# A change to a kernel

A Trainium2 kernel in Tile for eight cores. Each change is traced through the code before it is run; then its result is given, and at the end why.

## The inputs

From the reference program:

~~~python
D_MODEL = 1024
BATCH = 1
SEQ = 1024
DEPTH = 1
HEAD_DIM = 64
NSA_HEADS = 8
NSA_KV_HEADS = 2
SWA_HEADS = 8
SWA_KV_HEADS = 2
CMP_BLOCK = 32
CMP_STRIDE = 16
CMP_HIDDEN = 256
SLC_BLOCK = 64
N_SELECT = 16
NSA_WINDOW = 512
SWA_WINDOW = 128
Q_BLOCK = 128
RMS_EPS = 1e-6
NEG = -1e30
BIG = 1e30
NSA_WIDTH = NSA_HEADS * HEAD_DIM
SWA_WIDTH = SWA_HEADS * HEAD_DIM
KV_NSA = NSA_KV_HEADS * HEAD_DIM
KV_SWA = SWA_KV_HEADS * HEAD_DIM
SPLIT_SIZES = (NSA_WIDTH, 2 * KV_NSA, 2 * KV_NSA, 2 * KV_NSA, 3 * NSA_HEADS, NSA_WIDTH,
               SWA_WIDTH, 2 * KV_SWA, SWA_WIDTH, 2 * D_MODEL)
D_IN = sum(SPLIT_SIZES)
kernel_name = 'hybrid_nsa_swa_sink_gated_block'
_drawn_inputs = setup_float32
def setup_float32(seed: int = 0) -> dict:
    key = jax.random.key(0)
    ks = jax.random.split(key, 20)
    D, L, dh = D_MODEL, DEPTH, HEAD_DIM
    nrm = lambda k, shape, fan: jax.random.normal(k, shape, jnp.float32) * (fan ** -0.5)
    return {
        'x': jax.random.normal(ks[0], (BATCH, SEQ, D), jnp.float32),
        'c': jax.random.normal(ks[1], (BATCH, D), jnp.float32),
        'w_ada': nrm(ks[2], (L, D, 3 * D), D) * 0.5,
        'b_ada': 0.01 * jax.random.normal(ks[3], (L, 3 * D), jnp.float32),
        'g_pre': 1.0 + 0.05 * jax.random.normal(ks[4], (L, D), jnp.float32),
        'g_post': 1.0 + 0.05 * jax.random.normal(ks[5], (L, D), jnp.float32),
        'w_in': nrm(ks[6], (L, D, D_IN), D),
        'pe_cmp_k': 0.02 * jax.random.normal(ks[7], (L, CMP_BLOCK, dh), jnp.float32),
        'pe_cmp_v': 0.02 * jax.random.normal(ks[8], (L, CMP_BLOCK, dh), jnp.float32),
        'w_cmp_k1': nrm(ks[9], (L, CMP_BLOCK * dh, CMP_HIDDEN), CMP_BLOCK * dh),
        'w_cmp_k2': nrm(ks[10], (L, CMP_HIDDEN, dh), CMP_HIDDEN),
        'w_cmp_v1': nrm(ks[11], (L, CMP_BLOCK * dh, CMP_HIDDEN), CMP_BLOCK * dh),
        'w_cmp_v2': nrm(ks[12], (L, CMP_HIDDEN, dh), CMP_HIDDEN),
        'w_o_nsa': nrm(ks[13], (L, NSA_WIDTH, D), NSA_WIDTH),
        'w_o_swa': nrm(ks[14], (L, SWA_WIDTH, D), SWA_WIDTH),
        'w_out': nrm(ks[15], (L, D, D), D),
        'sinks': jax.random.normal(ks[16], (L, SWA_HEADS), jnp.float32),
    }
def setup_float32(seed=0):
    import zlib
    import numpy as np
    out = dict(_drawn_inputs(seed))
    spreads = {}
    factors = {'b_ada': 4.259, 'pe_cmp_k': 64.0, 'pe_cmp_v': 8.0}
    for name, (base, spread) in spreads.items():
        noise = np.random.default_rng([zlib.crc32(name.encode()), seed]).standard_normal(out[name].shape)
        drawn = base * np.exp(spread * noise) if base else spread * noise
        out[name] = __import__('jax').numpy.asarray(drawn.astype(out[name].dtype))
    for name, factor in factors.items():
        out[name] = (out[name] * factor).astype(out[name].dtype)
    return out
def setup_inputs():
    return {k: jnp.asarray(v).astype(jnp.bfloat16) for k, v in setup_float32(0).items()}
~~~

## The kernel

This version passes the check below.

~~~python
import functools
import ml_dtypes
import numpy as np
import concourse.bass as bass
from concourse import mybir
from concourse.kernels.custom_comms.operand import DstId
from concourse.libnrt import get_dma_mask_from_physical, logical_to_physical_core_id
BF = mybir.dt.bfloat16
F32 = mybir.dt.float32
ACT = mybir.ActivationFunctionType
ALU = mybir.AluOpType
AX = mybir.AxisListType
N = 8
S = 1024
D = 1024
P = 128
DH = 64
NCB = 63
NEG = -1e30
EPS = 1e-6
KA = 100
SINK = 64
def input_shard_spec():
    ax = ("core_a", "core_b", "hbm")
    return {
        "x": (None, "hbm", None),
        "w_cmp_k1": (None, None, ("core_b", "hbm")),
        "w_cmp_v1": (None, None, ("core_b", "hbm")),
    }
def _const_tables():
    i = np.arange(P)
    ident = np.eye(P)
    q, k = i[:, None], i[None, :]
    diag_s = np.where(k > q, NEG, 0.0)
    far_s = np.where(k <= q, NEG, 0.0)
    qpos = np.arange(S)
    end = 16 * np.arange(NCB) + 31
    cm = np.where(qpos[:, None] >= end[None, :], 0.0, NEG)
    cm_s = cm.reshape(8, P, NCB).transpose(1, 0, 2).reshape(P, 8 * NCB)
    ones = np.ones((P, P))
    run = np.concatenate([far_s, np.zeros((P, 3 * P)), diag_s], 1)
    c1 = np.concatenate([ident, 32.0 * ident, ones, run, far_s, diag_s, cm_s], 1)
    cm_t = np.full((P, S), NEG)
    cm_t[:NCB] = cm.T
    cm_t[SINK] = 0.0
    return c1.astype(ml_dtypes.bfloat16), cm_t.astype(ml_dtypes.bfloat16)
def _aug_tables():
    t = np.zeros((8, 5, KA - 64, S), np.float64)
    j = np.arange(S)
    end = 16 * np.arange(64) + 31
    for h in range(8):
        sl = 2.0 ** (-(h + 1))
        t[h, 0, 32] = 1.0
        t[h, 0, 33] = 1.0
        t[h, 0, 34] = -sl * (j // 128) * 128
        t[h, 0, 35] = -sl * (j % 128)
        for kind, row in ((1, 0), (2, 1), (3, 3)):
            t[h, kind, row] = 1.0
            t[h, kind, 32] = sl * (j // 128) * 128
            t[h, kind, 33] = sl * (j % 128)
            t[h, kind, 34] = 1.0
            t[h, kind, 35] = 1.0
        t[h, 4, 2, :64] = 1.0
        t[h, 4, 32, :64] = sl * (end // 128) * 128
        t[h, 4, 33, :64] = sl * (end % 128)
        t[h, 4, 34, :64] = 1.0
        t[h, 4, 35, :64] = 1.0
        t[h, 4, 3, SINK] = 1.0
    return t.astype(ml_dtypes.bfloat16)
@functools.cache
def _phys(node, logical):
    return logical_to_physical_core_id(logical, node, trn_type="TRN2")
def _chip(arm):
    r = arm.logical % N
    base = arm.logical - r
    return r, [_phys(arm.node_id_4, base + t) for t in range(N)], int(arm) % 128
def _masks(me, cores, per):
    order = sorted(range(len(cores)), key=lambda t: bin(get_dma_mask_from_physical(me, cores[t])).count("1"))
    taken, out = 0, [0] * len(cores)
    for t in order:
        free = get_dma_mask_from_physical(me, cores[t]) & ~taken
        mine = [e for e in range(16) if free >> e & 1][:per]
        assert len(mine) == per
        out[t] = sum(1 << e for e in mine)
        taken |= out[t]
    return out
def kernel(tc, ins, outs):
    nc = tc.nc
    out = outs[0]
    w_in = ins["w_in"]
    c1_np, cmt_np = _const_tables()
    c1_d = nc.inline_tensor(c1_np, name="tab_c1")
    cmt_d = nc.inline_tensor(cmt_np, name="tab_cmt")
    aug_d = nc.inline_tensor(_aug_tables(), name="tab_aug")
    ET = mybir.EngineType
    with tc.sbuf_pool(name="sb", bufs=1) as sb, tc.sbuf_pool(name="wk", bufs=2) as wk, tc.psum_pool(
        name="ps", bufs=6
    ) as psA, tc.psum_pool(name="pso", bufs=2) as psO:
        def T(name, shape, dt=BF):
            return sb.tile(shape, dt, name=name)
        def bank():
            return psA.tile([P, 512], F32, name="bank", tag="bank")
        def tileO():
            return psO.tile([P, 512], F32, name="op", tag="op")
        xn_mine = T("xn_mine", [P, 4, 8, P])
        xn_all = T("xn_all", [P, 8, 8, P])
        mod_mine = T("mod_mine", [P, 2], F32)
        mod_all = T("mod_all", [P, 8, 2], F32)
        gate_mine = T("gate_mine", [P, 1], F32)
        gate_all = T("gate_all", [P, 8, 1], F32)
        kraw = T("kraw", [P, S])
        ka = {b: T("ka_" + b, [P, S]) for b in ("s", "w", "b")}
        va = {b: T("va_" + b, [P, 8, 65]) for b in ("s", "w", "b")}
        gi_mine = T("gi_mine", [P, 8, 4], F32)
        gi = T("gi", [P, 8, 4], F32)
        hid_mine = T("hid_mine", [P, 64])
        hid = T("hid", [P, 2, 128])
        rec_a = T("rec_a", [P, 2, 4, 64])
        rec_b = T("rec_b", [P, 2, 4, 64])
        rec_o = T("rec_o", [P, 2, 8, 512])
        shared = [xn_all[:], mod_all[:], gate_all[:], gi[:], kraw[:], hid[:], rec_a[:], rec_b[:], rec_o[:]]
        shared += [ka[b][0:64, :] for b in ka] + [va[b][:] for b in va]
        def row_of(r, ph):
            return (r % 2) * 512 + ph * 256 + (r // 2) * 64
        with tc.collective(replica_groups=[list(range(N))], shared_outs=shared, sems=14) as cc, tc.manual_schedule(
            engines={ET.SP, ET.PE}
        ):
            e0, e1, eg, e2, e5, _ = cc.sems[:6]
            e3 = [cc.sems[5], cc.sems[12]]
            loc4 = cc.sems[13]
            e4 = cc.sems[6:10]
            loc = cc.sems[10]
            eb = cc.sems[11]
            def transfer(arm, phys, mask, sem, pieces):
                to = DstId(rid=arm.pa.rid, pnc=phys % N)
                return bass.RemoteDMATransfer(
                    dma_engine_mask=mask,
                    pieces=[
                        ([src], [bass.Dst(dst, rid=to.rid, pnc=to.pnc, write_sem=sem.sem)]) for src, dst in pieces
                    ],
                )
            def exchange(build, local=None):
                for arm in tc.SwitchCoreId([ET.Pool], n=512):
                    r, cores, me = _chip(arm)
                    tr = build(arm, r, cores, me)
                    if tr:
                        cc.remote_dma_fused(tr, local_sem=local)
            x_h = T("x_h", [P, 4, D])
            xv = ins["x"][0].rearrange("(t p) d -> p t d", p=P)
            cT = T("cT", [P, 8])
            bT = T("bT", [P, 3])
            gpre = T("gpre", [P, 8])
            epsd = T("epsd", [P, 2], F32)
            nc.vector.memset(epsd[:, 0:1], EPS * D)
            nc.vector.memset(epsd[:, 1:2], EPS)
            warm = T("warm", [P, 1], F32)
            c1 = T("c1", list(c1_np.shape))
            w_ada = T("w_ada", [P, 8, 384])
            wav = ins["w_ada"][0].rearrange("(k p) c -> p k c", p=P)
            nc.sync.dma_start(out=x_h[:, 0:1, :], in_=xv[:, 0:1, :])
            nc.scalar.dma_start(out=c1[:, 0:384], in_=c1_d[:, 0:384])
            nc.scalar.dma_start(out=cT[:], in_=ins["c"][0].rearrange("(k p) -> p k", p=P))
            nc.scalar.activation(out=warm[:], in_=epsd[:, 0:1], func=ACT.Sqrt)
            nc.sync.dma_start(out=x_h[:, 1:2, :], in_=xv[:, 1:2, :])
            nc.sync.dma_start(out=x_h[:, 2:4, :], in_=xv[:, 2:4, :])
            pid = nc.sync.partition_id()
            nc.sync.dma_start(out=w_ada[:, :, 0:256], in_=wav[:, :, bass.ds(pid * 256, 256)])
            nc.sync.dma_start(out=bT[:, 0:2], in_=ins["b_ada"][0, bass.ds(pid * 256, 256)].rearrange("(j p) -> p j", p=P))
            ident = c1[:, 0:128]
            ident32 = c1[:, 128:256]
            ones = c1[:, 256:384]
            run_s = c1[:, 384:1024]
            pair_s = c1[:, 1024:1280]
            cm_s = c1[:, 1280 : 1280 + 8 * NCB]
            w_sb = T("w_sb", [P, 8, 384])
            ws = T("ws", [P, 8, 384])
            wv = w_in[0].rearrange("(k p) c -> p k c", p=P)
            def wload(c0, n, col):
                nc.sync.dma_start(out=w_sb[:, :, c0 : c0 + n], in_=wv[:, :, bass.ds(col, n)])
            br = pid % 4
            gr = pid // 4
            kcol = 512 + br * 256 + (br // 3) * 1048 + gr * 64
            wload(0, 64, kcol)
            wload(64, 64, kcol + 128)
            nc.sync.dma_start(out=gpre[:], in_=ins["g_pre"][0].rearrange("(k p) -> p k", p=P))
            vsend = T("vsend", [P, 8, 65])
            vc = T("vc", [P, 130])
            negw = T("negw", [P, 8, 68])
            kc = T("kc", [P, P])
            pm = T("pm", [P, 8, 4, 4], F32)
            nc.gpsimd.memset(vsend[:], 1.0)
            nc.gpsimd.memset(negw[:], 0.0)
            nc.gpsimd.memset(vc[:], 0.0)
            nc.gpsimd.memset(vc[0:NCB, 64:65], 1.0)
            nc.gpsimd.memset(vc[SINK : SINK + 1, 129:130], 1.0)
            nc.gpsimd.memset(kc[0:64, :], 0.0)
            nc.gpsimd.memset(hid_mine[:], 0.0)
            nc.gpsimd.memset(gi_mine[:], 2.0)
            nc.gpsimd.memset(pm[:], 1e29)
            nc.gpsimd.memset(pm[:, :, 2, 0], 0.0)
            def norm(i):
                xt = x_h[:, i, :]
                ss = wk.tile([P, 1], F32, name="ss", bufs=4)
                if i % 2 == 0:
                    junk = wk.tile([P, D], BF, name="junk", bufs=1)
                    nc.scalar.activation(out=junk[:], in_=xt, func=ACT.Square, accum_out=ss[:])
                else:
                    junk2 = wk.tile([P, D], BF, name="junk2", bufs=1)
                    nc.vector.scalar_tensor_tensor(
                        out=junk2[:], in0=xt, scalar=1.0, in1=xt, op0=ALU.mult, op1=ALU.mult, accum_out=ss[:]
                    )
                rs = wk.tile([P, 1], F32, name="rs", bufs=4)
                nc.scalar.activation(out=rs[:], in_=ss[:], func=ACT.Sqrt, bias=epsd[:, 0:1])
                nc.vector.reciprocal(out=rs[:], in_=rs[:])
                dg = wk.tile([P, P], BF, name="dg", bufs=4)
                nc.vector.tensor_scalar(out=dg[:], in0=ident32, scalar1=rs[:], scalar2=None, op0=ALU.mult)
                for h in range(2):
                    tp = bank()
                    for k in range(4):
                        kk = 4 * h + k
                        nc.tensor.matmul(tp[:, k * P : (k + 1) * P], lhsT=x_h[:, i, kk * P : (kk + 1) * P], rhs=dg[:], start=True, stop=True)
                    dst = xn_mine[:, i, 4 * h : 4 * h + 4, :].rearrange("p k r -> p (k r)")
                    if h:
                        nc.scalar.copy(out=dst, in_=tp[:])
                    else:
                        nc.vector.tensor_copy(out=dst, in_=tp[:])
                def send_xn(arm, r, cores, me):
                    pair = [cores[r], cores[r ^ 1]]
                    m = _masks(me, pair, 8)
                    src = xn_mine[:, i].rearrange("p k s -> p (k s)")
                    dst = xn_all[:, (r % 2) * 4 + i].rearrange("p k s -> p (k s)")
                    return [transfer(arm, pair[t], m[t], e0, [(src, dst)]) for t in range(2)]
                exchange(send_xn, loc)
            wm0 = T("wm0", [P, 512])
            nc.vector.memset(wm0[:], 0.0)
            idle = bank()
            for _ in range(10):
                nc.tensor.matmul(idle[:], lhsT=wm0[:, 0:P], rhs=wm0[:], start=True, stop=True)
            norm(0)
            norm(1)
            mps = bank()
            for j in range(2):
                for k in range(8):
                    nc.tensor.matmul(
                        mps[:, j : j + 1], lhsT=w_ada[:, k, j * P : (j + 1) * P], rhs=cT[:, k : k + 1], start=k == 0, stop=k == 7
                    )
            nc.vector.tensor_tensor(out=mod_mine[:], in0=mps[:, 0:2], in1=bT[:, 0:2], op=ALU.add)
            def send_mod(arm, r, cores, me):
                m = _masks(me, cores, 2)
                return [transfer(arm, cores[t], m[t], e1, [(mod_mine[:], mod_all[:, r, :])]) for t in range(N)]
            exchange(send_mod, loc)
            norm(2)
            norm(3)
            idle = bank()
            for _ in range(5):
                nc.tensor.matmul(idle[:], lhsT=ident, rhs=x_h[:, 0, 0:512], start=True, stop=True)
            nc.scalar.activation(out=warm[:], in_=xn_mine[:, 3, 7, 0:1], func=ACT.Tanh)
            nc.vector.tensor_copy(out=w_sb[:, 0, 128:130], in_=xn_mine[:, 3, 3, 126:128])
            nc.scalar.copy(out=w_sb[:, 0, 130:132], in_=xn_mine[:, 3, 7, 126:128])
            wload(128, 64, pid * 64)
            wload(192, 64, pid * 64 + 1816)
            wg = T("wg", [P, 8, 24])
            nc.sync.dma_start(out=wg[:], in_=wv[:, :, 1280:1304])
            pe = T("pe", [32, 128])
            nc.sync.dma_start(out=pe[:, 0:64], in_=ins["pe_cmp_k"][0])
            nc.sync.dma_start(out=pe[:, 64:128], in_=ins["pe_cmp_v"][0])
            w1 = T("w1", [P, 32, 64])
            for kv, name in enumerate(("w_cmp_k1", "w_cmp_v1")):
                nc.sync.dma_start(
                    out=w1[64 * kv : 64 * kv + 64], in_=ins[name][0].rearrange("(t d) c -> d t c", t=32)
                )
            cc.wait_inc(e1, 16, acquire=[mod_all[:]])
            mod = mod_all[:].rearrange("p r j -> p (r j)")
            amul = T("amul", [P, 8], F32)
            nc.vector.scalar_tensor_tensor(out=amul[:], in0=mod[:, 8:16], scalar=1.0, in1=gpre[:], op0=ALU.add, op1=ALU.mult)
            hT = T("hT", [P, 8, P])
            pid_p = nc.gpsimd.partition_id()
            xn_halves = xn_mine[:].rearrange("p (f t) k (h r) -> p f t k h r", f=2, h=2)
            for k in range(8):
                nc.gpsimd.tensor_scalar(
                    out=hT[:, k, :].rearrange("p (f r) -> p f r", f=2),
                    in0=xn_halves[:, :, bass.ds(pid_p // 4, 1), k, bass.ds((pid_p // 2) % 2, 1), :].rearrange(
                        "p f o q r -> p (f o q) r"
                    ),
                    scalar1=amul[:, k : k + 1],
                    scalar2=mod[:, k : k + 1],
                    op0=ALU.mult,
                    op1=ALU.add,
                )
            shf = T("shf", [P, 8])
            nc.vector.tensor_copy(out=shf[:], in_=mod[:, 0:8])
            for k in range(8):
                nc.vector.tensor_scalar(
                    out=ws[:, k, 0:128], in0=w_sb[:, k, 0:128], scalar1=amul[:, k : k + 1], scalar2=None, op0=ALU.mult
                )
            pid_v = nc.vector.partition_id()
            bps = tileO()
            bc = T("bc", [P, 8], F32)
            def bias(j):
                for k in range(8):
                    nc.tensor.matmul(
                        bps[:, j : j + 1], lhsT=w_sb[:, k, j * P : (j + 1) * P], rhs=shf[:, k : k + 1], start=k == 0, stop=k == 7
                    )
            bias(0)
            idle = bank()
            for _ in range(5):
                nc.tensor.matmul(idle[:], lhsT=ident, rhs=x_h[:, 0, 0:512], start=True, stop=True)
            nc.vector.tensor_copy(out=bc[:, 0:1], in_=bps[:, 0:1])
            for k in range(8):
                nc.scalar.mul(out=ws[:, k, 128:256], in_=w_sb[:, k, 128:256], mul=amul[:, k : k + 1])
            cc.wait_inc(e0, 64, acquire=[xn_all[:]])
            def proj(j, h, between=None):
                ps = bank()
                for k in range(8):
                    if k == 4 and between:
                        between()
                    nc.tensor.matmul(
                        ps[:], lhsT=ws[:, k, j * P : (j + 1) * P], rhs=xn_all[:, 4 * h : 4 * h + 4, k, :], start=k == 0, stop=k == 7
                    )
                return ps
            kvT = T("kvT", [P, S])
            def values_of(h):
                vps = psO.tile([P, 4, 64], BF, name="vps", tag="op")
                for t in range(4):
                    nc.tensor.transpose(vps[:, t, :], kvT[64:128, (4 * h + t) * P : (4 * h + t + 1) * P], c1[64:128, 64:128])
                nc.vector.tensor_copy(out=vsend[:, 4 * h : 4 * h + 4, 0:64], in_=vps[:])
                def send_kv(arm, r, cores, me):
                    mates = cores[r - r % 4 : r - r % 4 + 4]
                    m = _masks(me, mates, 4)
                    b = r % 4
                    hs = slice(h * 512, (h + 1) * 512)
                    if b == 0:
                        pieces = [(kvT[:, hs], kraw[:, hs])]
                    else:
                        n = "swb"[b - 1]
                        vs = slice(4 * h, 4 * h + 4)
                        pieces = [
                            (kvT[0:64, hs], ka[n][0:64, hs]),
                            (vsend[:, vs].rearrange("p t c -> p (t c)"), va[n][:, vs].rearrange("p t c -> p (t c)")),
                        ]
                    return [transfer(arm, mates[t], m[t], e2, pieces) for t in range(4)]
                exchange(send_kv, loc)
            def kv_out(h, ps):
                m = h * 512 + (256 if h else 512)
                nc.vector.tensor_scalar(
                    out=kvT[:, h * 512 : m], in0=ps[:, 0 : m - h * 512], scalar1=bc[:, 0:1], scalar2=None, op0=ALU.add
                )
                if h:
                    nc.scalar.activation(out=kvT[:, m : m + 256], in_=ps[:, 256:512], func=ACT.Identity, bias=bc[:, 0:1])
            kv_out(0, proj(0, 0))
            kv_out(1, proj(0, 1, lambda: values_of(0)))
            bias(1)
            nc.vector.tensor_scalar(out=bc[:, 3:4], in0=bps[:, 1:2], scalar1=0.125, scalar2=None, op0=ALU.mult)
            peT = T("peT", [P, 32])
            hps = bank()
            hb = T("hb", [P, 2], F32)
            def hidden(col, n, rhs):
                for t in range(32):
                    for kv in range(2):
                        pr = slice(64 * kv, 64 * kv + 64)
                        nc.tensor.matmul(hps[pr, col : col + n], lhsT=w1[pr, t, :], rhs=rhs(pr, t), start=t == 0, stop=t == 31)
            def positions():
                pps = psO.tile([P, 32], BF, name="pps", tag="op")
                nc.tensor.transpose(pps[:], pe[:], c1[0:32, 0:32])
                nc.vector.tensor_copy(out=peT[:], in_=pps[:])
                hidden(64, 1, lambda pr, t: peT[pr, t : t + 1])
                nc.vector.tensor_copy(out=hb[:, 0:1], in_=hps[:, 64:65])
                nc.vector.tensor_scalar(out=hb[:, 1:2], in0=hps[:, 64:65], scalar1=0.5, scalar2=None, op0=ALU.mult)
            q2 = T("q2", [P, 2, S])
            qa, qb = q2[:, 0, :], q2[:, 1, :]
            for h in range(2):
                hs = slice(h * 512, (h + 1) * 512)
                ps = proj(1, h, None if h else lambda: values_of(1))
                if h == 0:
                    positions()
                nc.vector.tensor_scalar(
                    out=qa[0:64, hs], in0=ps[0:64, :], scalar1=0.125, scalar2=bc[0:64, 3:4], op0=ALU.mult, op1=ALU.add
                )
                nc.scalar.activation(out=qb[0:64, hs], in_=ps[64:128, :], func=ACT.Identity, scale=0.125, bias=bc[64:128, 3:4])
            zs = T("zs", [P, S])
            def z_half(h, between=None):
                ps = proj(2, h, between)
                thz = wk.tile([P, 512], BF, name="thz", bufs=1)
                zl = wk.tile([P, 512], BF, name="zl", bufs=1)
                def finish():
                    nc.scalar.activation(out=thz[:], in_=ps[:], func=ACT.Tanh, scale=0.5, bias=bc[:, 4:5])
                    nc.scalar.activation(out=zl[:], in_=ps[:], func=ACT.Identity, bias=bc[:, 2:3])
                    nc.vector.scalar_tensor_tensor(
                        out=zs[:, h * 512 : (h + 1) * 512], in0=thz[:], scalar=1.0, in1=zl[:], op0=ALU.add, op1=ALU.mult
                    )
                return finish
            wb = {"s": (ka["s"], va["s"], qa), "w": (ka["w"], va["w"], qa), "b": (ka["b"], va["b"], qb)}
            def blocks(b, i):
                lo = {"s": 0, "w": max(0, i - 4), "b": max(0, i - 1)}[b]
                far = {"s": -1, "w": i - 4, "b": i - 1}[b]
                return [(j, "diag" if j == i else "far" if j == far else "") for j in range(lo, i + 1)]
            def row_max_unit(i, unit):
                qs = slice(i * P, (i + 1) * P)
                ps = bank()
                segs = []
                for u, (b, j, m, part) in enumerate(unit):
                    if segs and segs[-1][0] == b:
                        segs[-1][2] += 1
                        segs[-1][4].append(m)
                    else:
                        segs.append([b, u, 1, j, [m], part])
                for b, u0, n, j0, ms, part in segs:
                    kt, _, qt = wb[b]
                    c = slice(u0 * P, (u0 + n) * P)
                    nc.tensor.matmul(ps[:, c], lhsT=qt[0:KA, qs], rhs=kt[0:KA, j0 * P : (j0 + n) * P], start=True, stop=True)
                for b, u0, n, j0, ms, part in segs:
                    c = slice(u0 * P, (u0 + n) * P)
                    res = pm[:, i, "swcb".index(b), part : part + 1]
                    if any(ms):
                        m0 = (j0 - i + 1 if b == "b" else j0 - i + 4) * P
                        nc.vector.tensor_tensor_reduce(
                            out=rmj[:, 0 : n * P],
                            in0=ps[:, c],
                            in1=(pair_s if b == "b" else run_s)[:, m0 : m0 + n * P],
                            scale=-1.0,
                            scalar=1e29,
                            op0=ALU.add,
                            op1=ALU.min,
                            accum_out=res,
                        )
                    else:
                        nc.vector.tensor_reduce(out=res, in_=ps[:, c], axis=AX.X, op=ALU.max, negate=True)
            rmj = T("rmj", [P, 512])
            def row_max_units(i):
                blk = [("b", j, m, 0) for j, m in blocks("b", i)]
                for b in "ws":
                    bl = blocks(b, i)
                    if b == "s" and len(blk) % 4 and len(bl) > 4 - len(blk) % 4 and len(bl) <= 4:
                        blk += [None] * (4 - len(blk) % 4)
                    base = len(blk)
                    parts = [(base + u) // 4 for u in range(len(bl))]
                    for u, (j, m) in enumerate(bl):
                        blk.append((b, j, m, parts[u] - parts[0]))
                res = []
                for u in range(0, len(blk), 4):
                    res.append([x for x in blk[u : u + 4] if x])
                return res
            def put_max(i):
                nc.vector.tensor_reduce(out=negw[:, i, 64:68], in_=pm[:, i], axis=AX.X, op=ALU.min)
                ps = bank()
                nc.tensor.matmul(ps[0:68, 0:128], lhsT=negw[:, i, :], rhs=ident, start=True, stop=True)
                nc.scalar.copy(out=q2[64:68, :, i * P : (i + 1) * P], in_=ps[64:68, 0:128].unsqueeze(1).to_broadcast([4, 2, P]))
            def scores(unit):
                ps = bank()
                for u, (i, b, j, m, _, _) in enumerate(unit):
                    qs = slice(i * P, (i + 1) * P)
                    c = slice(u * P, (u + 1) * P)
                    if b == "c":
                        nc.tensor.matmul(ps[:, c], lhsT=ident, rhs=cmt[:, qs], start=True, stop=False)
                        nc.tensor.matmul(ps[:, c], lhsT=kc[0:KA, :], rhs=qa[0:KA, qs], start=False, stop=True)
                    else:
                        kt, _, qt = wb[b]
                        nc.tensor.matmul(ps[:, c], lhsT=kt[0:KA, j * P : (j + 1) * P], rhs=qt[0:KA, qs], start=True, stop=True)
                w = len(unit) * P
                pt = wk.tile([P, 512], BF, name="pt", bufs=6)
                nc.scalar.activation(out=pt[:, :w], in_=ps[:, :w], func=ACT.Exp)
                for u, (i, b, j, m, _, _) in enumerate(unit):
                    c = slice(u * P, (u + 1) * P)
                    if m == "diag":
                        nc.gpsimd.affine_select(
                            out=pt[:, c], in_=pt[:, c], pattern=[[1, P]], base=0, channel_multiplier=-1, compare_op=ALU.is_ge, fill=0.0
                        )
                    elif m == "far":
                        nc.gpsimd.affine_select(
                            out=pt[:, c], in_=pt[:, c], pattern=[[-1, P]], base=-1, channel_multiplier=1, compare_op=ALU.is_ge, fill=0.0
                        )
                return pt
            ops = {}
            ons = {}
            def values(unit, pt):
                for u, (i, b, j, m, first, last) in enumerate(unit):
                    if i not in ops:
                        ops[i] = tileO()
                    op = ops[i]
                    lhsT = pt[:, u * P : (u + 1) * P]
                    if b == "c":
                        nc.tensor.matmul(op[:, 65:130], lhsT=lhsT, rhs=vc[:, 65:130], start=False, stop=True)
                        nc.tensor.matmul(op[:, 0:65], lhsT=lhsT, rhs=vc[:, 0:65], start=True, stop=True)
                        finish_a(i)
                    else:
                        o0 = {"b": 65, "w": 130, "s": 195}[b]
                        nc.tensor.matmul(
                            op[:, o0 : o0 + 65], lhsT=lhsT, rhs=wb[b][1][:, j, :], start=first, stop=last and b != "b"
                        )
            def finish_a(i):
                o4 = ops[i][:, 0:260].rearrange("p (b c) -> p b c", c=65)
                sm = wk.tile([P, 4], F32, name="sm")
                nc.vector.scalar_tensor_tensor(
                    out=sm[:], in0=o4[:, :, 64], scalar=1e-30, in1=gi[:, i, :], op0=ALU.max, op1=ALU.mult
                )
                rc = wk.tile([P, 4], F32, name="rc")
                nc.vector.reciprocal(out=rc[:], in_=sm[:])
                on = ons[i] = wk.tile([P, 4, 64], BF, name="on")
                nc.vector.tensor_tensor(
                    out=on[:], in0=o4[:, :, 0:64], in1=rc[:].unsqueeze(2).to_broadcast([P, 4, 64]), op=ALU.mult
                )
            ogT = T("ogT", [P, S])
            def finish_b(i):
                qs = slice(i * P, (i + 1) * P)
                on = ons.pop(i)
                ops.pop(i)
                tp = bank()[:, 0:128]
                nc.tensor.matmul(tp[64:128, :], lhsT=on[:, 1, :], rhs=ident, start=True, stop=True)
                for n, b in enumerate((0, 2, 3)):
                    nc.tensor.matmul(tp[0:64, :], lhsT=on[:, b, :], rhs=ident, start=n == 0, stop=n == 2)
                nc.vector.tensor_tensor(out=ogT[:, qs], in0=tp, in1=zs[:, qs], op=ALU.mult)
            def merge(g):
                ps = bank()
                for c in range(4):
                    for k in range(8):
                        nc.tensor.matmul(
                            ps[:, c * P : (c + 1) * P],
                            lhsT=wm[:, k, (4 * g + c) * P : (4 * g + c + 1) * P],
                            rhs=hT[:, k, :],
                            start=k == 0,
                            stop=k == 7,
                        )
                nc.scalar.activation(out=mt_all[:, g].rearrange("p c r -> p (c r)"), in_=ps[:], func=ACT.Tanh, scale=0.5)
            mt_all = T("mt_all", [P, 4, 4, P])
            def gate_row():
                cc.wait_inc(eg, 16, acquire=[gate_all[:]])
                gp = T("gp", [P, 8])
                nc.vector.tensor_tensor(out=gp[:], in0=gate_all[:].rearrange("p r j -> p (r j)"), in1=gpost[:], op=ALU.mult)
                ps = bank()
                for k in range(4):
                    for h in range(2):
                        nc.tensor.matmul(
                            ps[64 * h : 64 * h + 64, k * P : (k + 1) * P],
                            lhsT=gp[:, 4 * h + k : 4 * h + k + 1].to_broadcast([P, 64]),
                            rhs=ident,
                            start=True,
                            stop=True,
                        )
                nc.scalar.copy(out=grow[:], in_=ps[:])
            def row_max(i):
                for u in row_max_units(i):
                    row_max_unit(i, u)
            gpost = T("gpost", [P, 8])
            def aug(dst, kind, n):
                nc.sync.dma_start(out=dst, in_=aug_d[bass.ds(pid, 1), kind, :, :n].rearrange("o r c -> (o r) c"))
            nc.vector.tensor_copy(out=qa[64:KA, 0:2], in_=vsend[64:KA, 7, 62:64])
            nc.vector.tensor_copy(out=w_sb[:, 0, 256:258], in_=vsend[:, 7, 62:64])
            nc.vector.tensor_copy(out=w_sb[:, 0, 320:322], in_=vsend[:, 7, 62:64])
            nc.vector.tensor_copy(out=w_ada[:, 0, 256:258], in_=vsend[:, 7, 62:64])
            sink = T("sink", [P, 1])
            nc.sync.dma_start(out=sink[:], in_=ins["sinks"][0:1, bass.ds(pid, 1)].broadcast_to([P, 1]))
            aug(qa[64:KA], 0, S)
            aug(qb[64:KA], 0, S)
            aug(ka["s"][64:KA], 1, S)
            aug(ka["w"][64:KA], 2, S)
            aug(ka["b"][64:KA], 3, S)
            nc.sync.dma_start(out=c1[:, 384:], in_=c1_d[:, 384:])
            nc.sync.dma_start(out=w_ada[:, :, 256:384], in_=wav[:, :, bass.ds(pid * 128 + 2048, 128)])
            nc.sync.dma_start(out=bT[:, 2:3], in_=ins["b_ada"][0, bass.ds(pid * 128 + 2048, 128)].rearrange("(j p) -> p j", p=P))
            wload(256, 64, pid * 64 + 1304)
            wload(320, 64, pid * 64 + 2584)
            aug(kc[64:KA], 4, P)
            w2 = T("w2", [P, 2, 2, 64])
            nc.sync.dma_start(out=w2[:, 0], in_=ins["w_cmp_k2"][0].rearrange("(c p) d -> p c d", p=P))
            nc.sync.dma_start(out=w2[:, 1], in_=ins["w_cmp_v2"][0].rearrange("(c p) d -> p c d", p=P))
            cmt = T("cmt", [P, S])
            nc.sync.dma_start(out=cmt[:], in_=cmt_d[:, :])
            nc.sync.dma_start(out=gpost[:], in_=ins["g_post"][0].rearrange("(k p) -> p k", p=P))
            nc.sync.dma_start(out=kc[96:97, SINK : SINK + 1], in_=ins["sinks"][0:1, bass.ds(pid, 1)])
            xres = T("xres", [P, 2, 512])
            gps = bank()
            for k in range(8):
                nc.tensor.matmul(gps[:, 0:24], lhsT=hT[:, k, :], rhs=wg[:, k, :], start=k == 0, stop=k == 7)
            gx = T("gx", [P, 24], F32)
            nc.scalar.activation(out=gx[:], in_=gps[:, 0:24], func=ACT.Tanh, scale=0.5)
            nc.vector.tensor_scalar(out=gx[:], in0=gx[:], scalar1=0.25, scalar2=0.25, op0=ALU.mult, op1=ALU.add)
            nc.vector.tensor_scalar(out=gx[:], in0=gx[:], scalar1=1e-30, scalar2=None, op0=ALU.max)
            for c, j in ((0, 0), (2, 2), (3, 1)):
                nc.vector.reciprocal(out=gi_mine[:, :, c], in_=gx[:, 8 * j : 8 * j + 8])
            def send_branch(arm, r, cores, me):
                m = _masks(me, cores, 2)
                res = []
                for t in range(N):
                    pieces = []
                    for ph in range(2):
                        r0 = row_of(r, ph)
                        pieces.append((gi_mine[64 * ph : 64 * ph + 64, t, :], gi[r0 % P : r0 % P + 64, r0 // P, :]))
                    res.append(transfer(arm, cores[t], m[t], eb, pieces))
                return res
            exchange(send_branch, loc)
            grow = T("grow", [P, 512])
            def gate_send():
                mps = bank()
                for k in range(8):
                    nc.tensor.matmul(mps[:, 0:1], lhsT=w_ada[:, k, 256:384], rhs=cT[:, k : k + 1], start=k == 0, stop=k == 7)
                nc.vector.tensor_tensor(out=gate_mine[:], in0=mps[:, 0:1], in1=bT[:, 2:3], op=ALU.add)
                def send_gate(arm, r, cores, me):
                    m = _masks(me, cores, 2)
                    return [transfer(arm, cores[t], m[t], eg, [(gate_mine[:], gate_all[:, r, :])]) for t in range(N)]
                exchange(send_gate, loc)
            nsink = T("nsink", [P, 1], F32)
            nc.vector.tensor_scalar(out=nsink[:], in0=sink[:], scalar1=-1.0, scalar2=None, op0=ALU.mult)
            nc.vector.tensor_scalar(out=pm[:, :, 3, 3], in0=pm[:, :, 3, 3], scalar1=nsink[:], scalar2=None, op0=ALU.min)
            cc.wait_inc(e2, 32, acquire=[kraw[:]] + [ka[b][0:64, :] for b in ka] + [va[b][:] for b in va])
            kr = kraw[:].rearrange("p (b t) -> p b t", t=16)
            hidden(0, NCB, lambda pr, t: kr[pr, t // 16 : t // 16 + NCB, t % 16])
            hth = T("hth", [P, 64], F32)
            hsb = T("hsb", [P, 64], F32)
            nc.scalar.activation(out=hth[:, 0:NCB], in_=hps[:, 0:NCB], func=ACT.Tanh, scale=0.5, bias=hb[:, 1:2])
            nc.vector.tensor_scalar(out=hsb[:, 0:NCB], in0=hps[:, 0:NCB], scalar1=hb[:, 0:1], scalar2=None, op0=ALU.add)
            nc.vector.scalar_tensor_tensor(
                out=hid_mine[:, 0:NCB], in0=hth[:, 0:NCB], scalar=1.0, in1=hsb[:, 0:NCB], op0=ALU.add, op1=ALU.mult
            )
            def send_hid(arm, r, cores, me):
                mates = cores[r - r % 4 : r - r % 4 + 4]
                m = _masks(me, mates, 4)
                b = r % 4
                pieces = [
                    (hid_mine[64 * v : 64 * v + 64], hid[64 * (b % 2) : 64 * (b % 2) + 64, b // 2, 64 * v : 64 * v + 64])
                    for v in range(2)
                ]
                return [transfer(arm, mates[t], m[t], e5, pieces) for t in range(4)]
            exchange(send_hid, loc)
            gate_send()
            cc.wait_inc(
                loc,
                16 * 10,
                acquire_for_writing=[xn_mine[:], mod_mine[:], kvT[:], vsend[:], gate_mine[:], hid_mine[:], gi_mine[:]],
                block_collective=True,
            )
            wm = T("wm", [P, 8, 2 * D])
            woa = T("woa", [P, 4, D])
            wob = T("wob", [P, 4, D])
            wout = T("wout", [P, 8, D])
            xg = ins["x"][0].rearrange("(f g p) c -> g p f c", f=2, g=4)
            nc.vector.tensor_copy(out=wm[:, 0, 0:2], in_=hid_mine[:, 60:62])
            nc.vector.tensor_copy(out=wm[:, 0, 2:3], in_=gate_mine[:])
            for h in range(2):
                nc.sync.dma_start(out=wm[:, :, h * D : (h + 1) * D], in_=wv[:, :, 3096 + h * D : 3096 + (h + 1) * D])
            nc.sync.dma_start(out=woa[:], in_=ins["w_o_nsa"][0].rearrange("(k p) d -> p k d", p=P))
            nc.sync.dma_start(out=wob[:], in_=ins["w_o_swa"][0].rearrange("(k p) d -> p k d", p=P))
            for h in range(2):
                nc.sync.dma_start(
                    out=xres[64 * h : 64 * h + 64],
                    in_=xg[bass.ds(pid // 2, 1), :, :, h * 512 : (h + 1) * 512].rearrange("o p f c -> (o p) f c"),
                )
            nc.sync.dma_start(out=wout[:], in_=ins["w_out"][0].rearrange("(k p) d -> p k d", p=P))
            def finish_cmp():
                cc.wait_inc(e5, 16, acquire=[hid[:]])
                kcp = bank()
                for c in range(2):
                    nc.tensor.matmul(kcp[0:64, 0:NCB], lhsT=w2[:, 0, c, :], rhs=hid[:, c, 0:NCB], start=c == 0, stop=c == 1)
                for c in range(2):
                    nc.tensor.matmul(kcp[0:NCB, 64:128], lhsT=hid[:, c, 64 : 64 + NCB], rhs=w2[:, 1, c, :], start=c == 0, stop=c == 1)
                nc.vector.tensor_scalar(out=kc[0:64, :NCB], in0=kcp[0:64, 0:NCB], scalar1=0.5, scalar2=None, op0=ALU.mult)
                nc.scalar.mul(out=vc[0:NCB, 0:64], in_=kcp[0:NCB, 64:128], mul=0.5)
            def max_cmp():
                cps = bank()
                nc.tensor.matmul(cps[:, 0 : 8 * NCB], lhsT=ident, rhs=cm_s, start=True, stop=False)
                for t in range(8):
                    nc.tensor.matmul(
                        cps[:, t * NCB : (t + 1) * NCB], lhsT=qa[0:KA, t * P : (t + 1) * P], rhs=kc[0:KA, 0:NCB], start=False, stop=t == 7
                    )
                nc.vector.tensor_reduce(
                    out=pm[:, :, 2, 0], in_=cps[:, 0 : 8 * NCB].rearrange("p (t c) -> p t c", t=8), axis=AX.X, op=ALU.max, negate=True
                )
            row_max(0)
            bias(2)
            nc.vector.tensor_copy(out=bc[:, 2:3], in_=bps[:, 2:3])
            nc.vector.tensor_scalar(out=bc[:, 4:5], in0=bps[:, 2:3], scalar1=0.5, scalar2=None, op0=ALU.mult)
            for k in range(8):
                nc.scalar.mul(out=ws[:, k, 256:384], in_=w_sb[:, k, 256:384], mul=amul[:, k : k + 1])
            put_max(0)
            z_done = z_half(0)
            row_max(4)
            z_done()
            mt = mt_all[:].rearrange("p g c r -> p (g c) r")
            yss = T("yss", [P, 2, 2], F32)
            yb0 = T("yb0", [P, 2], F32)
            yrs = T("yrs", [P, 2], F32)
            ysum = T("ysum", [P, 2], F32)
            yg = T("yg", [P, 2, 2, 256])
            fin = T("fin", [P, 2, 2, 256])
            us = [T(f"u{ph}", [P, 8, 64]) for ph in range(2)]
            def output_u(ph, hs=(0, 1)):
                if 0 in hs:
                    cc.wait_inc(e3[ph], 16, acquire=[rec_a[:, ph], rec_b[:, ph]])
                for h in hs:
                    ya, yb = bank(), bank()
                    for dst, w, rec in ((ya, woa, rec_a), (yb, wob, rec_b)):
                        for c in range(4):
                            for k in range(4):
                                nc.tensor.matmul(
                                    dst[:, c * 64 : (c + 1) * 64],
                                    lhsT=w[:, k, (4 * h + c) * P : (4 * h + c + 1) * P],
                                    rhs=rec[:, ph, k, :],
                                    start=k == 0,
                                    stop=k == 3,
                                )
                    t12 = []
                    for n, src in enumerate((ya, yb)):
                        t = wk.tile([P, 4, 64], BF, name=f"t{n}")
                        t12.append(t)
                        nc.vector.scalar_tensor_tensor(
                            out=t[:],
                            in0=mt[:, 8 * n + 4 * h : 8 * n + 4 * h + 4, 64 * ph : 64 * ph + 64],
                            scalar=1.0,
                            in1=src[:, 0:256].rearrange("p (c r) -> p c r", c=4),
                            op0=ALU.add,
                            op1=ALU.mult,
                        )
                    nc.vector.tensor_tensor(out=us[ph][:, 4 * h : 4 * h + 4, :], in0=t12[0][:], in1=t12[1][:], op=ALU.add)
            yos = {}
            def output_y(ph, kk):
                if kk == 0:
                    yos[ph] = [bank() for _ in range(2)]
                yo = yos[ph]
                for n in range(2):
                    for k in range(4 * kk, 4 * kk + 4):
                        for h in range(2):
                            c0 = h * 512 + n * 256
                            nc.tensor.matmul(
                                yo[n][64 * h : 64 * h + 64, 0:256],
                                lhsT=us[ph][:, k, :],
                                rhs=wout[:, k, c0 : c0 + 256],
                                start=k == 0,
                                stop=k == 7,
                            )
            def output_g(ph):
                yo = yos[ph]
                for n in range(2):
                    jk = wk.tile([P, 256], BF, name="jk")
                    nc.scalar.activation(out=jk[:], in_=yo[n][:, 0:256], func=ACT.Square, scale=0.5, accum_out=yss[:, ph, n : n + 1])
                stats(ph)
                for n in range(2):
                    nc.vector.tensor_tensor(out=yg[:, ph, n, :], in0=yo[n][:, 0:256], in1=grow[:, n * 256 : (n + 1) * 256], op=ALU.mult)
            def stats(ph):
                nc.vector.tensor_tensor(out=ysum[:, ph : ph + 1], in0=yss[:, ph, 0:1], in1=yss[:, ph, 1:2], op=ALU.add)
                for h in range(2):
                    nc.vector.tensor_scalar(
                        out=yb0[64 * h : 64 * h + 64, ph : ph + 1],
                        in0=ysum[64 - 64 * h : 128 - 64 * h, ph : ph + 1],
                        scalar1=4.0 / D,
                        scalar2=4.0 * EPS,
                        op0=ALU.mult,
                        op1=ALU.add,
                    )
            def output_fin(ph):
                nc.scalar.activation(out=yrs[:, ph : ph + 1], in_=ysum[:, ph : ph + 1], func=ACT.Sqrt, bias=yb0[:, ph : ph + 1], scale=4.0 / D)
                nc.vector.reciprocal(out=yrs[:, ph : ph + 1], in_=yrs[:, ph : ph + 1])
                for n in range(2):
                    sl = slice(n * 256, (n + 1) * 256)
                    nc.vector.scalar_tensor_tensor(
                        out=fin[:, ph, n, :], in0=yg[:, ph, n, :], scalar=yrs[:, ph : ph + 1], in1=xres[:, ph, sl], op0=ALU.mult, op1=ALU.add
                    )
                    def send_out(arm, r, cores, me):
                        m = _masks(me, [cores[0]], 8)[0]
                        return [transfer(arm, cores[0], m, e4[2 * ph + n], [(fin[:, ph, n, :], rec_o[:, ph, r, sl])])]
                    exchange(send_out, loc4)
            def store(ph):
                rows = out[0].rearrange("(e f g p) c -> f p g e c", e=2, f=2, g=4)[ph]
                for arm in tc.SwitchCoreId([ET.Pool, ET.SP], n=512):
                    r, cores, me = _chip(arm)
                    if r == 0:
                        for n in range(2):
                            cc.wait_inc(e4[2 * ph + n], 64, acquire=[rec_o[:, ph, :, n * 256 : (n + 1) * 256]])
                        for h in range(2):
                            for e in range(2):
                                nc.sync.dma_start(
                                    out=rows[:, :, e, h * 512 : (h + 1) * 512],
                                    in_=rec_o[64 * h : 64 * h + 64, ph].rearrange("p (g e) c -> p e g c", e=2)[:, e],
                                )
            def send_o(ph):
                def build(arm, r, cores, me):
                    m = _masks(me, cores, 2)
                    pr = slice(64 * (r % 2), 64 * (r % 2) + 64)
                    res = []
                    for t in range(N):
                        rows = slice(row_of(t, ph), row_of(t, ph) + 64)
                        pieces = [(ogT[0:64, rows], rec_a[pr, ph, r // 2, :]), (ogT[64:128, rows], rec_b[pr, ph, r // 2, :])]
                        res.append(transfer(arm, cores[t], m[t], e3[ph], pieces))
                    return res
                exchange(build)
            SEQ = [0, 4, 1, 5, 2, 6, 3, 7]
            POS = {i: n for n, i in enumerate(SEQ)}
            LAG = 2
            pending = []
            due = {}
            step = 0
            def drain(keep):
                while len(pending) > keep:
                    unit, pt = pending.pop(0)
                    for x in [x for x in due if due[x] <= step or any(POS[x] == POS[y[0]] - 2 for y in unit)]:
                        del due[x]
                        finish_b(x)
                        if POS[x] == 3:
                            send_o(0)
                    values(unit, pt)
                    for x in unit:
                        if x[1] == "c":
                            due[x[0]] = step + 3
            for pos, i in enumerate(SEQ):
                blk = [(SEQ[pos - 1], "c", 0, "", True, True)] if pos > 1 and pos != 4 else []
                for b in "wsb":
                    bl = blocks(b, i)
                    blk += [(i, b, j, m, u == 0, u == len(bl) - 1) for u, (j, m) in enumerate(bl)]
                if pos in (1, 3, 7):
                    blk.append((0 if pos == 1 else i, "c", 0, "", True, True))
                units = [blk[u : u + 4] for u in range(0, len(blk), 4)]
                nxt = [SEQ[x] for x in ([2], [3, 4])[pos]] if pos < 2 else SEQ[pos + 3 : pos + 4]
                ahead = [(x, u) for x in nxt for u in row_max_units(x)]
                for n, unit in enumerate(units):
                    pt = scores(unit)
                    if pos == 0:
                        finish_cmp()
                        z_done = z_half(1, max_cmp)
                        put_max(SEQ[1])
                        put_max(SEQ[0])
                        cc.wait_inc(eb, 16, acquire=[gi[:]])
                    if n == max(1, len(units) - 2) and 0 < pos < 7:
                        put_max(SEQ[pos + 1])
                    take = len(ahead) if n == len(units) - 1 else -(-len(ahead) // (len(units) - n))
                    for x, u in ahead[:take]:
                        row_max_unit(x, u)
                    ahead = ahead[take:]
                    drain(LAG - 1)
                    pending.append((unit, pt))
                    step += 1
                    if pos == 1 and n == 1:
                        z_done()
                    if n == 1 and pos in (2, 3, 4):
                        merge(pos - 2)
                    if pos == 4 and n == 0:
                        gate_row()
                    if pos == 5 and n == 1:
                        merge(3)
                    if pos == 7 and n == 1:
                        output_u(0)
            drain(1)
            step += 1
            for x in list(due):
                if x != SEQ[7]:
                    del due[x]
                    finish_b(x)
            drain(0)
            output_y(0, 0)
            finish_b(SEQ[7])
            send_o(1)
            nc.scalar.activation(out=warm[:], in_=ogT[:, 7 * P : 7 * P + 1], func=ACT.Sqrt, scale=0.0)
            output_y(0, 1)
            output_g(0)
            output_fin(0)
            output_u(1)
            output_y(1, 0)
            output_y(1, 1)
            output_g(1)
            output_fin(1)
            store(0)
            store(1)
            cc.wait_inc(loc4, 32, acquire_for_writing=[fin[:]], block_collective=True)
~~~

## The check

Each version is built for the chip and then run in the instruction-level simulator with its race detector on. The run must end, and the outputs must be finite and agree with the reference within bounds. A version can fail by a data race, a semaphore race, a deadlock, NaN or inf, wrong values, a read of memory that it has not written, or a refusal by the build. The simulator fills memory that was never written with NaN and refuses most reads of bytes that still belong to an earlier tile. Tile gives a tile its slot at its first write; tiles of one tag take their slots in the order in which the code first writes them, while other ready work may be reordered; a deadlock over slots is found when the kernel is built.

## Change 1, to the kernel above

~~~diff
--- before.py
+++ after.py
@@ -754,6 +754,8 @@
                         out=fin[:, ph, n, :], in0=yg[:, ph, n, :], scalar=yrs[:, ph : ph + 1], in1=xres[:, ph, sl], op0=ALU.mult, op1=ALU.add
                     )
                     def send_out(arm, r, cores, me):
+                        if r == 0:
+                            return []
                         m = _masks(me, [cores[0]], 8)[0]
                         return [transfer(arm, cores[0], m, e4[2 * ph + n], [(fin[:, ph, n, :], rec_o[:, ph, r, sl])])]
                     exchange(send_out, loc4)
@@ -762,13 +764,18 @@
                 for arm in tc.SwitchCoreId([ET.Pool, ET.SP], n=512):
                     r, cores, me = _chip(arm)
                     if r == 0:
+                        for h in range(2):
+                            nc.sync.dma_start(
+                                out=rows[:, 0, 0, h * 512 : (h + 1) * 512],
+                                in_=fin[64 * h : 64 * h + 64, ph].rearrange("p n c -> p (n c)"),
+                            )
                         for n in range(2):
-                            cc.wait_inc(e4[2 * ph + n], 64, acquire=[rec_o[:, ph, :, n * 256 : (n + 1) * 256]])
+                            cc.wait_inc(e4[2 * ph + n], 56, acquire=[rec_o[:, ph, :, n * 256 : (n + 1) * 256]])
                         for h in range(2):
                             for e in range(2):
                                 nc.sync.dma_start(
-                                    out=rows[:, :, e, h * 512 : (h + 1) * 512],
-                                    in_=rec_o[64 * h : 64 * h + 64, ph].rearrange("p (g e) c -> p e g c", e=2)[:, e],
+                                    out=rows[:, 1 - e :, e, h * 512 : (h + 1) * 512],
+                                    in_=rec_o[64 * h : 64 * h + 64, ph].rearrange("p (g e) c -> p e g c", e=2)[:, e, 1 - e :],
                                 )
             def send_o(ph):
                 def build(arm, r, cores, me):
~~~

### Trace

1. The diff, in order.
 - `send_out`: arm `r == 0` returns `[]`. Touches `e4[2*ph+n]`, `loc4`, `rec_o[:, ph, 0, sl]` on core 0.
 - `store`, arm 0: two new `nc.sync.dma_start` per `ph`, from `fin[64h:64h+64, ph]` to `rows[:, 0, 0, ...]`.
 - `store`: the wait on `e4[2*ph+n]` goes from 64 to 56.
 - `store`: the copies from `rec_o` take `1 - e :` on the g axis, source and destination.
 - Unchanged but depending on these: the last line, `cc.wait_inc(loc4, 32, acquire_for_writing=[fin[:]], block_collective=True)`.

2. What an empty list does. `exchange` runs `tr = build(arm, r, cores, me)`, then `if tr: cc.remote_dma_fused(tr, local_sem=local)`. For r = 0 the list is empty, so arm 0 issues no remote DMA and names no `local_sem`. Arms 1 to 7 behave as before. The guard means that no empty transfer list reaches the call.

3. Unit of the counts. Do the semaphores count engines or calls?
 - `send_xn` has two transfers with 8 engines each, 16 engines in all; `send_mod` has eight with 2 each, again 16. `send_kv`, `send_branch`, `send_hid` and `send_gate` use 16 too.
 - Calls passing `loc`: four from `norm`, one mod, two from `values_of`, one branch, one hidden, one gate, which is 10. The wait is `16 * 10`. So a call adds 16 when it uses 16 engines.
 - `send_out` uses `_masks(me, [cores[0]], 8)[0]`, 8 engines, in four calls (ph 0 and 1, n 0 and 1). At one count per engine that is 4 * 8 = 32, which matches the constant in the final wait. At 16 per call it would be 64, which would not.
 - Receiving side: 8 senders * 8 engines = 64 matches the old `e4` wait; `e0` is two senders by 8 engines by four tiles = 64. The count is per engine at both ends.

4. The new `e4` count. Senders 1 to 7 with 8 engines give 7 * 8 = 56 on each of the four semaphores on core 0. The wait asks for 56, and nothing else increments `e4`. It is met only once all seven have landed, so the receiving count closes.

5. Does `store` still cover every output row, with the right data?
 - `row_of(r, ph)` is `(r % 2) * 512 + ph * 256 + (r // 2) * 64`. In the view `(e f g p) c` that is e = r % 2, f = ph, g = r // 2. Core 0 owns e = 0, g = 0, which is `rows[:, 0, 0, :]`, 64 rows.
 - For h = 0 the new copy takes `fin[0:64, ph]`, shape [64, 2, 256], viewed as [64, 512], into columns 0 to 511. For h = 1 it takes partitions 64 to 127 into columns 512 to 1023. `output_y` puts column `h * 512 + n * 256` on partition half h and index n, so the layout agrees.
 - For e = 0 the slice `1 - e :` is `1:`, so g = 1, 2, 3 come from `rec_o` slots r = 2, 4, 6. For e = 1 it is `0:`, so slots 1, 3, 5, 7. Slot 0, now never written, is excluded from each copy. The 16 blocks over both `ph` are covered once each.

6. Is the slot-0 hole read anyhow? The acquire in the `e4` wait names `rec_o[:, ph, :, ...]` with slot 0 included, but an acquire states ownership and moves no bytes. The DMA sources leave slot 0 out, so no NaN reaches the output this way.

7. Is `fin` complete when SP reads it? `output_fin(ph)` writes `fin[:, ph, n, :]` on VectorE through the local tile `fin`, and `store(ph)` comes later in the code. The DMA is an ordinary access to that tile, so the dependency from VectorE to SP is tracked. Both `ph` halves are written before `store(0)` is reached. The operands are SBUF to DRAM, bf16 from `T`'s default like the old `rec_o` source. On core 0 no remote send reads `fin` any more. Two reads would not conflict in any case.

8. The local side. Who raises `loc4` on core 0?
 - The only `exchange` calls passing `loc4` are the four in `output_fin`, all building with `send_out`.
 - On core 3, for example: after ph 0, n 0 the count is 8; after n 1, 16; after ph 1, n 0 it is 24; after n 1, 32. The wait of 32 passes.
 - On core 0: after each of the four calls nothing has been issued, so the value stays 0, 0, 0, 0.
 - The final wait sits at the top level of the kernel body, outside any `SwitchCoreId`, and carries no test of r. Core 0 runs it too, asking for 32.
 - Could another core raise `loc4` on core 0? `transfer` gives receivers `sem.sem` as `write_sem`, which is `e4[...]` here; `loc4` goes only as `local_sem`, the sender's own completion count. Apart from its definition, no other line names `loc4`. So core 0 waits for 32 with nothing left that could increment it.

9. Does anything before that line stop the run first? Core 0's `e4` waits are met (step 4), its stores are legal, and other cores depend on core 0 only for exchanges that still happen (`send_o`, `send_hid` and the rest). The other seven cores get their 32. Core 0 therefore reaches the last wait with its output stores issued and stays there. The Trainium skill's guide to hangs lists an unsatisfiable set of semaphore waits as a usual cause at kernel level.

10. Weighing. Receiving count, output slicing and the direct store from `fin` all hold. The send hunk also took away core 0's four local increments, while the closing wait on `loc4` for 32 is still executed by every core. The stall depends on no schedule: it is certain, and it precedes any comparison of outputs. The forecast is a hang on core 0 at the last line.

Verdict before the run: it deadlocks (chance of passing: 4 in 100).

### Result

The version deadlocked.

~~~text
concourse.bass_interp.DeadlockException: Deadlock detected!
 Core 0 deadlocked waiting for Sem114 (collective_13_88), sem=0 is_ge 32 in instruction I-29412
 Core 0 deadlocked waiting for Sem97 (barrier_Pool_Activation_PE_DVE_SP_release), sem=0 is_ge 1 in instruction I-29421
~~~

## Trying a fix

Step 8 found this fault. Sem114 (collective_13_88) on core 0 is `loc4`, `cc.sems[13]`: it stands at 0 against the 32 of the closing `cc.wait_inc`. The barrier wait on Sem97 likely follows from Pool being held. Only cores that send must announce that count.

~~~diff
--- before.py
+++ after.py
@@ -865,3 +865,6 @@
             store(0)
             store(1)
-            cc.wait_inc(loc4, 32, acquire_for_writing=[fin[:]], block_collective=True)
+            for arm in tc.SwitchCoreId([ET.Pool], n=512):
+                r, cores, me = _chip(arm)
+                if r:
+                    cc.wait_inc(loc4, 32, acquire_for_writing=[fin[:]], block_collective=True)
~~~

Cores 1 to 7 still wait for 4 * 8 = 32 local counts, while core 0, which sends nothing from `fin`, announces none. Its direct stores are ordinary tracked reads. Arms may announce different totals, as `store` already does with `e4`. The new risk is the blocking wait inside a Pool switch and the padding at its join; a race that the stall hid is possible too. Both seem small beside the certain cure of the missing count. Chance of passing: 86 in 100.

The patched version passed the check.

The run confirms that limiting the `loc4` wait to the arms with `r` nonzero lets the kernel end with correct outputs in the simulator; it was not run on a chip. The patch cures the fault: core 0 has no local send to wait for, and the sending cores keep theirs. It gives up no part of the change and adds no order. The direct stores and the narrowed copies passed together, so neither was tested alone. The printed code shows no other place to mend.

## Why change 1 failed

A wait needs increments that exist on the core that runs it; this follows from the code and from `block_collective=True`, which makes the line a real Pool wait. Without that flag the count would still be announced on core 0, and every announced count is waited for at the end of the kernel, so dropping the flag would not cure it. Before the change all eight cores ran the same four `send_out` calls, so a wait outside every arm suited each of them. A chip would hang too: the hang guide lists unsatisfiable semaphore waits as a usual cause (not run).

The trace in hindsight. The forecast was right, and step 8 decided it. Step 3's recount holds: ten `loc` calls of 16, four `loc4` calls of 8. Step 4's 7 × 8 = 56 holds, and the patched version keeps that 56. Step 5's slices cover slots 2, 4, 6 and 1, 3, 5, 7.

Step 9 says "The other seven cores get their 32"; the message names core 0 alone, which agrees. The patched version settles the open doubts of steps 5 to 7 for the simulator: the direct store from `fin` and the unwritten slot 0 passed the check.

To carry over. When one core's arm stops sending, count its local completion semaphore as well as the receivers' semaphores, and look for any `cc.wait_inc`, blocking or not, that still announces the old total on the core that no longer sends.
